# A change to a kernel

A Trainium2 kernel in raw Bass. Each change is traced through the code before it is run; then its result is given, and at the end why.

## The inputs

From the reference program:

~~~python
D_MODEL = 1024
BATCH = 1
SEQ = 256
DEPTH = 2
HEAD_DIM = 64
N_HEADS_A = D_MODEL // (2 * HEAD_DIM)
N_HEADS_B = D_MODEL // (2 * HEAD_DIM)
N_HEADS_C = D_MODEL // (2 * HEAD_DIM)
A_WIDTH = N_HEADS_A * HEAD_DIM
B_WIDTH = N_HEADS_B * HEAD_DIM
HYB_IN = 3 * A_WIDTH + 3 * B_WIDTH + N_HEADS_B
DIFF_QK = 2 * N_HEADS_C * HEAD_DIM
DIFF_V = N_HEADS_C * 2 * HEAD_DIM
D_FF = 2816
CONV_WIDTH = 3
ROPE_THETA = 10000.0
DILATED_PATTERNS = ((128, 1), (512, 4), (2048, 16))
BLOCK_Q = 128
NORM_EPS = 1e-6
SUBLN_EPS = 1e-5
N_EVEN = (DEPTH + 1) // 2
N_ODD = DEPTH // 2
CHUNK = 64
Q_BLOCK = 128
EPS = 1e-6
A_HEADS = 8
A_NOPE = 64
A_ROPE = 32
A_VDIM = 64
A_QLORA = 256
A_KVLORA = 128
B_HEADS = 4
B_DIM = 64
POOL_WINDOWS = (2, 4, 8, 16)
POOL_CH = 64
A_WIDTH_2 = A_HEADS * A_VDIM
B_WIDTH_2 = B_HEADS * B_DIM
C_WIDTH = len(POOL_WINDOWS) * POOL_CH
D_MIX = A_WIDTH_2 + B_WIDTH_2 + C_WIDTH
A_IN = A_QLORA + A_KVLORA + A_ROPE
B_IN = 3 * B_WIDTH_2
D_IN = A_IN + B_IN + C_WIDTH
def setup_inputs(seed=0):
    out = dict(first_inputs(seed))
    for name, value in second_inputs(seed + 1).items():
        if name != "x":
            out[name + "_2"] = value
    return out
def setup_inputs(seed=0):
    import zlib
    import numpy as np
    out = dict(_drawn_inputs(seed))
    spreads = {}
    factors = {'q_norm_g_2': 5.3,
     'kv_norm_g_2': 3.049,
     'final_g_2': 21.821,
     'pool_scale_2': 2.824,
     'b_group_2': 15.222}
    for name, (base, spread) in spreads.items():
        noise = np.random.default_rng([zlib.crc32(name.encode()), seed]).standard_normal(out[name].shape)
        drawn = base * np.exp(spread * noise) if base else spread * noise
        out[name] = __import__('jax').numpy.asarray(drawn.astype(out[name].dtype))
    for name, factor in factors.items():
        out[name] = (out[name] * factor).astype(out[name].dtype)
    return out
~~~

## The kernel

This version passes the check below. Parts that the changes do not touch are left out, as marked.

~~~python
import math
import numpy as np
import concourse.bass as bass
from concourse import mybir
from contextlib import ExitStack
F32 = mybir.dt.float32
F32R = mybir.dt.float32r
ALU = mybir.AluOpType
ACT = mybir.ActivationFunctionType
AX = mybir.AxisListType
P = 128
S = 256
NT = S // P
D = 1024
KT = D // P
HD = 64
# ... lines 17 to 19 left out
NE = 32
NG = 4
EG = NE // NG
DE = 256
LAYERS = 2
CH = 2048
RING = 3
AHEAD = 2
NEG = -1e30
# ... lines 29 to 51 left out
CAP = 64
NPAIR = NE // 2
NQUAD = NE // 4
LANES = NE // 2
# ... lines 56 to 82 left out
    at, out = 0, {}
# ... lines 84 to 87 left out
SMALL, SMALL_N = _columns([
# ... lines 89 to 91 left out
CONST, CONST_N = _columns([
# ... lines 93 to 99 left out
T_TILES = [8, 8, 8, 8, 8, 8] + [8, 3, 8, 8] * LAYERS
T_BASE = [sum(T_TILES[:q]) for q in range(len(T_TILES) + 1)]
# ... lines 102 to 107 left out
def t_layer(l, j):
    return 6 + 4 * l + j
def build(nc, x, stream, router, small, const, fgain, out):
    es = ExitStack()
    with es:
        def sb(name, shape, dt=F32):
            return es.enter_context(nc.sbuf_tensor(name, shape, dt))
        def sem(name):
# ... lines 116 to 124 left out
        xh = sb("x_high", [P, KT, S], F32R)
        xl = sb("x_low", [P, KT, S], F32R)
# ... lines 127 to 160 left out
        sml = sb("small_sb", [P, SMALL_N])
# ... lines 162 to 175 left out
        f_w = [s[:, i * S:(i + 1) * S] for s, i in ((spare_c, 1), (spare_c, 2), (spare_s, 0), (spare_s, 1),
                                                    (spare_c, 0), (spare_s, 2))]
        rope_flat, stick_flat = (a[:, :, :].rearrange("p t d -> p (t d)") for a in (rope_a, sT))
# ... lines 179 to 187 stand in the diff
            return nc.alloc_sbuf_tensor_at(name, shape, dt, offset=at)
        half_at = [[(ring_at if i < 9 else ch_at - 9 * 4 * CH) + (2 * i + half) * 2 * CH for half in range(2)] for i in range(12)]
        half_at += [[tok_at, tok_at + 2 * CH], [probs_at + 4 * CH, qk_tok_at], [fg_at, rope_a_at]]
        half_at += [[rope_b_at, probs_at + 2 * CH], [xh_at + 4 * CH, xh_at + 6 * CH]]
        slot = [[over(f"expert_part{i}_{half}", [P, CH // 2], F32, half_at[i][half]) for half in range(2)]
                for i in range(SLOTS)]
        over_chunk = [over(f"overflow_chunk{j}", [P, CH], F32, half_at[RING + j][0]) for j in range(3)]
        tok_high = over("tok_high", [P, NT, D], F32R, v_at)
        tok_low = over("tok_low", [P, NT, D], F32R, gh_at)
        kept = over("routing_kept", [P, NT * (LANES + NE)], F32, c_tok_at + 4 * (2 * P + NT * (P + 2 * NE)))
        pos, share_over = kept[:, 0:NT * LANES], kept[:, NT * LANES:]
        xg = [over(f"slots_x{i}", [P, KT, 4 * CAP], F32, xh_at + i * 4 * KT * 4 * CAP) for i in range(2)]
        pick = over("pick", [P, 2, NT, 4 * CAP], F32R, probs_at)
        spread = over("spread", [P, 3, NT, P], F32R, sm_at)
        ys_high = over("result_high", [P, D], F32R, rope_b_at)
        ys_low = over("result_low", [P, D], F32R, probs_at + 2 * CH)
        hidT = over("hid_turned", [P, 2, P], F32, c_tok_at)
        turner = over("turner", [P, NT, P + 2 * NE], F32R, c_tok_at + 4 * 2 * P)
# ... lines 206 to 212 stand in the diff
        B = [es.enter_context(nc.psum_tensor(f"bank{i}", [P, 512], F32)) for i in range(8)]
        x_in = [sem(f"x_in{t}") for t in range(NT)]
        head_in, const_in, small_in, fg_in, out_done = map(sem, (
            "const_head_in", "const_in", "small_in", "fg_in", "out_done"))
        half_in = [[sem(f"chunk_in{i}_{part}") for part in range(2)] for i in range(RING)]
        w_high, w_low, chunk_used = map(sem, ("w_high_ready", "w_low_ready", "chunk_used"))
        ssq_ready, rstd_ready, tok_ready = map(sem, ("ssq_ready", "rstd_ready", "tok_ready"))
        pool_step = sem("pool_step")
        t_done, t_high, t_low = map(sem, ("t_done", "t_high_ready", "t_low_ready"))
        h_ready, bank_done = sem("h_ready"), sem("bank_done")
        dve_step, act_step = sem("dve_step"), sem("act_step")
        qk_tok_ready, qk_tr, qkT_ready, v_ready = map(sem, ("qk_tok_ready", "qk_transposed", "qkT_ready", "v_ready"))
        rows_done, fmask_ready = sem("forget_rows_done"), sem("forget_mask_ready")
        f_z, f_neg, f_ln, negc_ready = map(sem, ("forget_z_ready", "forget_neg_ready", "forget_ln_ready", "neg_c_ready"))
        s_done, nm_ready, p_ready, p_tr, pT_ready, pv_done, o_done = map(sem, (
            "scores_done", "neg_max_ready", "probs_ready", "probs_transposed", "probsT_ready", "pv_done", "o_done"))
        hss_ready, hrs_ready, lam_sum, lam_exp = map(sem, ("head_ssq_ready", "head_rstd_ready", "lam_sum", "lam_exp"))
        conv_init, conv_ready, silu_ready, hid_ready, g_high, g_low = map(sem, (
            "conv_init", "conv_ready", "silu_ready", "hid_ready", "hid_high_ready", "hid_low_ready"))
        m_silu, m_hid, m_tr, m_turned = map(sem, (
            "expert_silu_ready", "expert_hid_ready", "expert_hid_transposed", "expert_hid_turned"))
        zero_ready = sem("zero_ready")
        slot_in = [[sem(f"expert_part_in{i}_{half}") for half in range(2)] for i in range(SLOTS)]
        part_used = sem("expert_part_used")
        lanes_ready, place_done, pick_ready, turner_ready, spread_done, spread_ready, comb_ready, route_ready = map(sem, (
            "lanes_ready", "places_done", "pick_ready", "turner_ready", "spread_done", "spread_ready", "combine_ready",
            "route_ready"))
        tok_high_ready, tok_low_ready, gx_done, x_even, x_odd = map(sem, (
            "tok_high_ready", "tok_low_ready", "slots_gathered", "slots_even_ready", "slots_odd_ready"))
        ys_half_done, ys_high_ready, ys_ready, sc_done = map(sem, (
            "result_half_done", "result_high_ready", "result_ready", "scatter_done"))
        over_turn = [sem(f"overflow_turn{l}") for l in range(LAYERS)]
        over_in = [sem(f"overflow_chunk_in{l}") for l in range(LAYERS)]
        c_ssq_ready, c_rstd_ready, c_tok_ready, mla_group, mla_q_copied = map(sem, (
            "c_ssq_ready", "c_rstd_ready", "c_tok_ready", "mla_group_done", "mla_q_copied"))
        z_done, na_ready, nexp_ready, ln_ready, sp_ready, cum_done, d_ready, a_ready, spv_done = map(sem, (
            "stick_z_done", "stick_na_ready", "stick_exp_ready", "stick_ln_ready", "stick_sp_ready", "stick_cum_done",
            "stick_d_ready", "stick_a_ready", "stick_pv_done"))
# ... lines 251 to 258 stand in the diff
            return con[:, lo + a:hi if b is None else lo + b]
        def ps(name, a=0, b=None):
            lo, hi = SMALL[name]
            return sml[:, lo + a:hi if b is None else lo + b]
        ident = cs("ident")
        @block.sync
        def _(sync):
# ... lines 266 to 271 left out
            sync.dma_start(sml[:, :], small).then_inc(small_in, 16)
# ... lines 273 to 287 left out
            def load_part(l, i):
# ... lines 289 to 291 left out
                elif at == ONCE_SLOTS_X:
                    sync.wait_ge(r_products, l + 1)
                elif at == ONCE_RESULT:
                    sync.wait_ge(pv_done, 32 + 8 * (l + 1))
                elif at == 14:
                    sync.wait_ge(router_low, l + 1)
# ... lines 298 to 310 left out
                for half in range(2):
                    c, lo = part_source(l, i, half)
                    sync.dma_start(slot[at][half][:, :], stream[c][:, lo:lo + CH // 2]).then_inc(slot_in[at][half], 16)
# ... lines 314 to 328 left out
            def link(ins):
                step[0] += 1
                ins.then_inc(pool_step, 1)
                pool.wait_ge(pool_step, step[0])
# ... lines 333 to 371 left out
        def _(act):
            step = [0]
            norm = [0]
            def link(ins):
                step[0] += 1
                ins.then_inc(act_step, 1)
                act.wait_ge(act_step, step[0])
# ... lines 379 to 398 left out
            def high(q, dst, gain, free):
# ... lines 400 to 418 left out
            def softmaxes(first, heads, between=None):
                for a in heads:
# ... lines 421 to 423 left out
                    for t, lo, hi in ((0, 0, 128), (1, 128, 384)):
                        ins = nc.scalar.activation(pr[:, a % 2, lo:hi], sm[:, a % 2, lo:hi], ACT.Exp,
                                                   bias=nmax[:, a, t:t + 1], scale=-1.0,
# ... lines 427 to 557 left out
            nc.scalar.activation(f_w[0], B[2][0:8, 0:S], ACT.Identity,
                                 bias=sml[0:8, SMALL["b_f"][0]:SMALL["b_f"][1]]).then_inc(f_z, 1)
# ... lines 560 to 584 left out
            for l in range(LAYERS):
# ... lines 586 to 605 left out
                def mla_plain(i, at, with_v):
# ... lines 607 to 609 left out
                    for t in range(NT):
                        src = B[first + t][:, 0:512 if with_v else 384].rearrange("p (a d) -> p a d", a=4)
                        if with_v:
                            nc.scalar.activation(v[:, t, 256 * (i % 2):256 * (i % 2) + 256].rearrange("p (a d) -> p a d", a=4),
                                                 src[:, :, HD:2 * HD], ACT.Copy).then_inc(v_ready, 1)
                        nc.scalar.activation(mla_tok[i % 2][:, t, :].rearrange("p (a d) -> p a d", a=4)[:, :, 0:HD],
                                             src[:, :, 0:HD], ACT.Copy).then_inc(mla_q_copied, 1)
# ... lines 617 to 629 left out
                def other_mixers(a):
                    if a == 2:
                        act.wait_ge(pool_d, l + 1)
                        for j in range(2):
                            ins = nc.scalar.activation(dT[:, 2 * j:2 * j + 2, :],
                                                       B[6 + j][0:HD, :].rearrange("p (g s) -> p g s", g=2), ACT.Copy)
                        ins.then_inc(pool_dT, 1)
                softmaxes(32 + 8 * l, range(2, 8), other_mixers)
                split(c0 + C_OUT2)
                split(c0 + C_OUT2 + 1)
# ... lines 640 to 647 stand in the diff
                for t in range(NT):
                    nc.scalar.activation(tok_high[:, t, :], tok[:, t, :], ACT.Copy).then_inc(tok_high_ready, 1)
                act.wait_ge(r_sub, l + 1)
                nc.scalar.activation(rw[:, 2, 0:8], rw[:, 1, 0:8], ACT.Exp).then_inc(r_exp, 1)
# ... lines 652 to 654 left out
        def _(dve):
            step = [0]
            tt, ts, stt = nc.vector.tensor_tensor, nc.vector.tensor_scalar, nc.vector.scalar_tensor_tensor
            def link(ins):
                step[0] += 1
                ins.then_inc(dve_step, 1)
                dve.wait_ge(dve_step, step[0])
            def split(c, off=0):
# ... lines 663 to 666 left out
                for half in range(2):
                    cols = slice(half * n, half * n + n)
                    dve.wait_ge(w_high, off * (2 * RING) + (2 * c + half + 1))
                    tt(wl[:, u, cols], raw[:, u, cols], wh[:, u, cols].bitcast(F32), ALU.subtract).then_inc(w_low, 1)
# ... lines 671 to 673 left out
            def normed(n):
                dve.wait_ge(rstd_ready, 2 * n + 1)
                ts(tok[:, 0, :], h[:, 0, :], rstd[:, 0:1], None, ALU.mult).then_inc(tok_ready, 1)
                dve.wait_ge(rstd_ready, 2 * n + 2)
                for half in range(2):
                    cols = slice(half * 512, half * 512 + 512)
                    ts(tok[:, 1, cols], h[:, 1, cols], rstd[:, 1:2], None, ALU.mult).then_inc(tok_ready, 1)
            def low(q, dst, hi, gain):
                for k in range(T_TILES[q]):
                    b, at = t_place(k)
                    dve.wait_ge(t_high, T_BASE[q] + k + 1)
                    stt(dst[:, k, :], B[4 + b][:, at * S:at * S + S], gain(k), hi[:, k, :].bitcast(F32),
                        ALU.mult, ALU.subtract).then_inc(t_low, 1)
            def one(k):
                return cs("ones", 0, 1)
            def rope(n, c, banks, cos, sin):
                dve.wait_ge(chunk_used, c + 1)
                for t in range(NT):
                    src = B[banks + t][:, :].rearrange("p (a d) -> p a d", a=8)
# ... lines 693 to 701 left out
                    tt(qk_tok[:, t, :], rope_a[:, t, :], rope_b[:, t, :], ALU.add).then_inc(qk_tok_ready, 1)
# ... lines 703 to 709 left out
            def attention(first, n, masks, scale, dv, diff, between=None, score_bank=0, turned_bank=6):
# ... lines 711 to 731 left out
                def outputs(a):
# ... lines 733 to 736 left out
                    for t in range(NT):
                        z = B[4 + a % 2][:, t * dv:(t + 1) * dv]
                        col = (a // 2 if diff else a) * dv
# ... lines 740 to 771 left out
            def add_bank(t, half, c):
# ... lines 773 to 778 left out
                tt(h[:, t, cols], h[:, t, cols], B[2 * half + t][:, :], ALU.add).then_inc(h_ready, 1)
# ... lines 780 to 787 left out
            def glu(l):
                c0 = C_FFN[l]
                cw = SMALL["conv_w"][0] + l * 3 * FT
                def tile(f, fi, u, buf):
# ... lines 792 to 802 left out
                    tt(gl[:, buf, u, :], hid[:, u, :], gh[:, buf, u, :].bitcast(F32), ALU.subtract).then_inc(g_low, 1)
# ... lines 804 to 818 left out
                for t, half in ((0, 0), (0, 1), (1, 0), (1, 1)):
                    add_bank(t, half, c if t and half else None)
            def route(l):
# ... lines 822 to 872 stand in the diff
                dve.wait_ge(r_exp2, l + 1)
                link(ts(col(19), col(13), 1.0, None, ALU.add))
# ... lines 875 to 894 stand in the diff
                    dve.wait_ge(gx_done, 4 * (l * NG + g) + j + 1)
                    gain = ps("norm2_g", l * KT + 2 * j, l * KT + 2 * j + 2).unsqueeze(2).broadcast_to([P, 2, 4 * CAP])
                    tt(xg[g % 2][:, 2 * j:2 * j + 2, :], bank[:, :].rearrange("p (k s) -> p k s", k=2), gain,
                       ALU.mult).then_inc(x_odd, 1)
                def combined(q):
                    dve.wait_ge(spread_ready, q0 + q + 1)
                    turned = B[1 if q else 2][:, 0:NT * (P + 2 * NE)].rearrange("p (t n) -> p t n", t=NT)
# ... lines 902 to 906 left out
                def add():
                    for half in range(2):
                        dve.wait_ge(sc_done, 2 * (q0 + NQUAD) - 1 + half)
                        for t in range(NT):
                            cols = slice(half * 512, half * 512 + 512)
                            tt(h[:, t, cols], h[:, t, cols], B[4 + 2 * half + t][:, :], ALU.add)
                route(l)
                for j in (1, 3):
                    slots_odd(0, j, B[4 + j])
# ... lines 916 to 922 stand in the diff
                    lane_experts(share), ALU.is_gt, ALU.mult)
                nc.vector.tensor_copy(route_i[:, 0:1], rw[:, 0, 0:1]).then_inc(route_ready, 1)
                for p in range(NPAIR):
# ... lines 926 to 928 left out
                    stt(m_hidden[:, :], m_gate[:, :], comb[:, p:p + 1], B[0][:, DE:2 * DE], ALU.mult, ALU.mult).then_inc(m_hid, 1)
# ... lines 930 to 933 left out
                    for half in range(2 * (p % 2)):
                        dve.wait_ge(ys_high_ready, 2 * (q0 + q) + half + 1)
                        cols = slice(half * 512, (half + 1) * 512)
                        tt(ys_low[:, cols], B[2 + half][:, :], ys_high[:, cols].bitcast(F32), ALU.subtract).then_inc(ys_ready, 1)
# ... lines 938 to 942 left out
                with dve.If(overflow):
# ... lines 944 to 950 left out
                    dve.wait_ge(turn_is, 3 + 12 * NE)
                    for half in range(2):
                        for t in range(NT):
                            cols = slice(half * 512, half * 512 + 512)
                            ins = tt(h[:, t, cols], h[:, t, cols], B[4 + 2 * half + t][:, :], ALU.add)
                    ins.then_inc(turn_is, 1)
                    dve.wait_ge(turn_is, 4 + 12 * NE)
                nc.vector.engine_nop().then_inc(h_ready, 4)
            def gained(n, ready):
                dve.wait_ge(fg_in, 16 * ready)
                for t in range(NT):
# ... lines 962 to 967 stand in the diff
            split(C_FB)
            dve.wait_ge(head_in, 16)
            dve.wait_ge(small_in, 16)
            low(T_L0, xl, xh, lambda k: ps("attn_g", k, k + 1))
            split(1)
            split(AHEAD)
            for j in range(2):
                lo = SMALL["lam"][0] + 2 * j * HD
# ... lines 976 to 981 stand in the diff
            link(ts(f_w[4], f_w[0], -1.0, 0.0, ALU.mult, ALU.max))
            dve.wait_ge(f_ln, 1)
            dve.wait_ge(f_neg, 1)
            link(tt(f_w[5], f_w[4], f_w[3], ALU.add))
            link(nc.vector.memset(f_w[2], 1.0))
            nc.vector.tensor_tensor_scan(f_w[4], f_w[2], f_w[5], 0.0, ALU.mult, ALU.add)\
                .then_inc(negc_ready, 1)
            def forget_masks(first):
                for i in range(first, first + 4):
# ... lines 991 to 994 left out
                    tt(forget_mask[i][:, P:384], rows, cs("causal", P, 384), ALU.add).then_inc(fmask_ready, 1)
# ... lines 996 to 1040 left out
            for l in range(LAYERS):
# ... lines 1042 to 1051 left out
                for t in range(NT):
# ... lines 1053 to 1058 left out
                    tt(kr_tok[:, t, :], rope_a[:, t, 0:32], rope_b[:, t, 0:32], ALU.add).then_inc(c_tok_ready, 1)
                scaled(n, c0 + 3, 2, [(0, 256, HD ** -0.5), (256, 512, 1.0)])
                low(t_layer(l, 1), cl, ch, lambda k: ps("c_g", l * 3 + k, l * 3 + k + 1))
                def stick_masked(first):
                    for i in range(first, first + 2):
                        dve.wait_ge(z_done, 4 * l + i + 1)
                        link(tt(zm[:, i, :], B[4 + i % 2][:, 0:384], cs("strict"), ALU.add))
                        stt(sw[:, i, :], zm[:, i, :], -1.0, zm[:, i, :], ALU.mult, ALU.min).then_inc(na_ready, 1)
                def mla_rotated(i):
                    first = MLA_BANKS[i]
                    for t in range(NT):
                        dve.wait_ge(mla_q_copied, 8 * l + 2 * i + t + 1)
                        src = B[first + t][:, 0:384].rearrange("p (a d) -> p a d", a=4)
# ... lines 1072 to 1086 left out
                def stick_minus(first):
                    for i in range(first, first + 2):
                        dve.wait_ge(cum_done, 4 * l + i + 1)
                        tt(zm[:, i, :], zm[:, i, :], B[4 + i % 2][:, 0:384], ALU.subtract).then_inc(d_ready, 1)
# ... lines 1091 to 1096 left out
                for i in range(4):
                    dve.wait_ge(ln_ready, 4 * l + i + 1)
                    stt(sw[:, i, :], zm[:, i, :], 0.0, sw[:, i, :], ALU.max, ALU.add).then_inc(sp_ready, 1)
# ... lines 1100 to 1110 left out
                start, rest = attention(32 + 8 * l, 8, lambda a: cs("chunked"), MLA_SCALE, HD, False, other_outputs, 2, 0)
                start()
                rest()
                nc.vector.engine_nop().then_inc(tok_ready, 2)
                split(c0 + C_OUT2)
# ... lines 1116 to 1122 stand in the diff
                moe(l)
            gained(9, 2)
        @block.tensor
        def _(pe):
            mm = nc.tensor.matmul
            def product(o, ah, al, bh, bl, start, stop, **kw):
                mm(o, ah, bh, start=start, stop=False, **kw)
# ... lines 1130 to 1133 left out
            def group(c0, n, banks, width, q=None, done=None):
                kt = KT // n
                for j in range(n):
                    u = (c0 + j) % RING
                    for t in range(NT):
                        for kk in range(kt):
                            k = j * kt + kk
                            if t == 0 and kk % (kt // 2) == 0:
                                low_half(c0 + j, kk // (kt // 2))
                            if q is not None and t == 0:
                                pe.wait_ge(t_low, T_BASE[q] + k + 1)
                            ins = product(banks[t], xh[:, k, t * P:(t + 1) * P], xl[:, k, t * P:(t + 1) * P],
                                          wh[:, u, kk * width:(kk + 1) * width], wl[:, u, kk * width:(kk + 1) * width],
                                          k == 0, k == KT - 1)
                        if done is not None and j == n - 1 and t < NT - 1:
                            ins.then_inc(done, 1)
                    ins.then_inc(chunk_used, 1)
                    yield j
            def narrow(high, low, width, o, q):
                for k in range(KT):
                    lo = k * width
                    pe.wait_ge(t_low, T_BASE[q] + k + 1)
                    ins = product(o[0:width, 0:S], high[:, lo:lo + width], low[:, lo:lo + width], xh[:, k, :], xl[:, k, :],
                                  k == 0, k == KT - 1)
                return ins
# ... lines 1159 to 1175 left out
            def transposes(q, src, need, nk=KT, sem=None):
                pe.wait_ge(tok_ready if sem is None else sem, need)
# ... lines 1178 to 1183 left out
            def ready(q):
                pe.wait_ge(t_low, T_BASE[q + 1])
# ... lines 1186 to 1222 left out
            def attention(first, n, operands, v_of, dv, between=None, score_bank=0, turned_bank=6):
# ... lines 1224 to 1238 left out
                def values(a):
# ... lines 1240 to 1246 left out
                    mm(z[:, dv:2 * dv], pt[:, 2 * P:3 * P], v_of(a, 1), start=False, stop=True).then_inc(pv_done, 1)
# ... lines 1248 to 1265 left out
            def down(c, off, buf, last, first=False):
                u = c % RING
                for t in range(NT):
                    for half in range(2):
                        for k in range(2):
                            if t == 0 and half == 0:
                                low_half(c, k, off)
                            lo = k * D + half * 512
# ... lines 1274 to 1279 left out
            def glu(l):
                c0 = C_FFN[l]
                f0 = l * FT
                def up(fi, u, c, off, q=None):
# ... lines 1284 to 1286 left out
                    for g in range(2):
                        for k in range(KT):
                            if g == 0 and k % (KT // 2) == 0:
                                low_half(c, k // (KT // 2), off)
                            lo = k * 2 * P + g * P
                            if q is not None and g == 0:
                                pe.wait_ge(t_low, T_BASE[q] + max(k, 2) + 1)
# ... lines 1294 to 1311 left out
            def moe(l):
# ... lines 1313 to 1315 left out
                def gather(g, j, o, sources):
                    for kk in range(2):
                        k = 2 * j + kk
                        for src in sources:
                            for t in range(NT):
                                ins = mm(o[:, kk * 4 * CAP:(kk + 1) * 4 * CAP], src[:, t, k * P:(k + 1) * P],
                                         pick[:, g % 2, t, :], start=kk == 0 and t == 0 and src is tok_high,
                                         stop=t == NT - 1 and src is tok_low, skip_group_check=True)
# ... lines 1324 to 1330 stand in the diff
                    pe.wait_ge(comb_ready, q0 + q + 1)
                    gather(g, j, B[1], (tok_high, tok_low)).then_inc(gx_done, 1)
# ... lines 1333 to 1339 stand in the diff
                    w = P + 2 * NE
                    for t in range(NT):
                        ins = mm(B[1 if q else 2][:, t * w:(t + 1) * w], pick[:, q // 2 % 2, t, (q % 2) * P:(q % 2 + 1) * P],
                                 turner[:, t, :], start=True, stop=True)
                    ins.then_inc(spread_done, 1)
                def up(p):
                    n = 4 * (l * NG + p // 4 + 1)
# ... lines 1347 to 1391 left out
                def scatter(q, half):
                    pe.wait_ge(ys_ready, 2 * (q0 + q) + half + 1)
                    cols = slice(half * 512, (half + 1) * 512)
                    for t in range(NT):
                        o, to_tokens = B[4 + 2 * half + t][:, :], spread[:, q % 3, t, :]
                        mm(o, to_tokens, ys_high[:, cols], start=q == 0, stop=False, skip_group_check=True)
                        ins = mm(o, to_tokens, ys_low[:, cols], start=False, stop=q == NQUAD - 1, skip_group_check=True)
                    ins.then_inc(sc_done, 1)
                def clear_sums():
                    for half in range(4):
                        for j in range(4):
                            mm(B[4 + half][:, j * P:(j + 1) * P], zero[:, :], zero[:, :], start=True, stop=False,
# ... lines 1404 to 1419 stand in the diff
                pe.wait_ge(turner_ready, l + 1)
                spreads(0, 4 * l * NG)
# ... lines 1422 to 1437 left out
                with pe.If(overflow):
# ... lines 1439 to 1450 left out
                    with pe.Fori(0, NE) as e:
                        pe.wait_ge(over_in[l], e * 48 + 48)
                        for t in range(NT):
# ... lines 1454 to 1464 left out
                            for half in range(2):
                                for k in range(2):
                                    lo = k * D + half * 512
# ... lines 1468 to 1478 left out
            narrow(wh[:, C_FB, :], wl[:, C_FB, :], 8, B[2], T_L0).then_inc(chunk_used, 1)
# ... lines 1480 to 1500 left out
            for l in range(LAYERS):
# ... lines 1502 to 1532 left out
                def latent_q(g):
                    u = (c0 + C_UQ) % RING
                    for t in range(NT):
                        for k in range(2):
                            if g == 0 and t == 0:
                                low_half(c0 + C_UQ, k)
                            lo = k * 768 + g * 384
# ... lines 1540 to 1543 left out
                def latent_kv(g):
# ... lines 1545 to 1547 left out
                    for t in range(NT):
                        lo = g * 512
# ... lines 1550 to 1566 left out
                def other_mixers(a):
                    if a == 0:
                        pe.wait_ge(qkT_ready, 2 * (n + 5))
                        for g in range(4):
                            o = B[6 + g // 2][0:HD, (g % 2) * S:(g % 2 + 1) * S]
                            col = 768 + g * HD
                            mm(o, v[:, 0, col:col + HD], cs("pool", g * 384, g * 384 + S), start=True, stop=False,
                               skip_group_check=True)
# ... lines 1575 to 1577 left out
                    if a == 3:
                        pe.wait_ge(pool_dT, l + 1)
                        for t in range(NT):
                            for g in range(4):
                                lo = SMALL["pool_w"][0] + (l * 4 + g) * HD
# ... lines 1583 to 1586 left out
                        for i in range(4):
                            pe.wait_ge(a_ready, 4 * l + i + 1)
                            lo, col = i * HD, 512 + i * HD
# ... lines 1590 to 1603 left out
                rest()
                transposes(t_layer(l, 2), tok, tokens_ready())
                out_projection(c0 + C_OUT2, t_layer(l, 2))
# ... lines 1607 to 1617 stand in the diff
            sync.wait_ge(part_used, LAYER_PARTS + last_part(14) + 1)
            sync.dma_start(fg[:, :], fgain[1]).then_inc(fg_in, 16)
            for t in range(NT):
# ... lines 1621 to 1623 left out
def _constants():
    f = np.float32
    con = np.zeros((P, CONST_N), f)
    def put(name, a):
        lo, hi = CONST[name]
# ... lines 1629 to 1664 left out
    put("iota", np.tile(np.arange(8, dtype=f), (P, 1)))
    put("iota64", np.tile(np.arange(8, dtype=f) - 64, (P, 1)))
    put("minus_half", np.full((P, 16), -0.5, f))
    put("before", (i[:, None] < i[None, :]).astype(f))
    put("slot", np.tile(np.arange(P, dtype=f), (P, 1)))
# ... lines 1670 to 1673 left out
def _stream(a):
# ... lines 1675 to 1681 left out
        for lo, hi in groups:
# ... lines 1683 to 1697 left out
    for l in range(LAYERS):
# ... lines 1699 to 1709 left out
        for e in range(NE):
            gate, up, down = (a[k][l, e // EG, e % EG] for k in ("w_gate_2", "w_up_2", "w_down_2"))
            both = np.concatenate([tiles(gate), tiles(up)], axis=2)
# ... lines 1713 to 1720 left out
def _small(a):
    small = np.zeros((P, SMALL_N), np.float32)
    def put(name, part):
        lo, hi = SMALL[name]
# ... lines 1725 to 1758 left out
~~~

## The check

Each version is built for the chip and then run in the instruction-level simulator with its race detector on. The run must end, and the outputs must be finite and agree with the reference within bounds. A version can fail by a data race, a semaphore race, a deadlock, NaN or inf, wrong values, a read of memory that it has not written, or a refusal by the build. The simulator fills memory that was never written with NaN and refuses most reads of bytes that still belong to an earlier tile.

## Change 1, to the kernel above

~~~diff
--- before.py
+++ after.py
@@ -179,9 +179,9 @@
         forget_mask = [zm[:, i, :] for i in range(4)] + [a[:, i * 384:(i + 1) * 384] for a in (rope_flat, stick_flat) for i in range(2)]
         spare_q = qk_tok[:, :, :].rearrange("p t d -> p (t d)")
         rw = spare_q[:, 0:384].rearrange("p (j n) -> p j n", j=24)
-        rbig = spare_q[:, 512:512 + NT * NE].rearrange("p (t n) -> p t n", t=NT)
         rl = spare_q[:, 384:384 + NT * (NG + NE)].rearrange("p (t n) -> p t n", t=NT)
-        rT = spare_q[0:NG + NE, 640:640 + S]
+        second_log, same, rank, hot = (spare_q[:, at:at + NT * NE] for at in (512, 640, 704, 768))
+        hots = spare_q[:, 768:768 + 2 * NT * NE]
         lanes, share = spare_q[:, 576:576 + NT * LANES], spare_q[:, 960:960 + NT * NE]
         comb = sb("combine", [P, NPAIR])
         def over(name, shape, dt, at):
@@ -206,7 +206,9 @@
         m_gate = over("expert_gate", [P, DE], F32, sT_at + 8 * DE)
         m_hidden = over("expert_hid", [P, DE], F32, sT_at + 12 * DE)
         router_raw = rope_a[:, 1, P:P + KT * (NG + NE)]
-        router_wh, router_wl = (sb(f"router_{n}", [P, KT * (NG + NE)], F32R) for n in ("high", "low"))
+        router_w = sb("router_parts", [P, 2, KT * (NG + NE)], F32R)
+        router_wh, router_wl = router_w[:, 0, :], router_w[:, 1, :]
+        runs = sb("runs", [P, NT * NE + NT * NG])
         route_f = sb("route_values", [P, 32])
         route_i = sb("route_integers", [P, 32], mybir.dt.int32)
         zero = sb("zero", [P, P], F32R)
@@ -251,8 +253,8 @@
         pool_d, pool_dT, pool_y = map(sem, ("pool_d_done", "pool_dT_ready", "pool_y_done"))
         router_in, router_high, router_low = map(sem, ("router_in", "router_high_ready", "router_low_ready"))
         r_products = sem("router_products_done")
-        r_biased, r_done, r_sub, r_exp, r_dif, r_exp2 = map(sem, (
-            "router_biased", "router_done", "router_sub_ready", "router_exp_ready", "router_dif_ready", "router_exp2_ready"))
+        r_sub, r_exp, r_dif, r_exp2 = map(sem, (
+            "router_sub_ready", "router_exp_ready", "router_dif_ready", "router_exp2_ready"))
         block = es.enter_context(nc.Block())
         def cs(name, a=0, b=None):
             lo, hi = CONST[name]
@@ -640,8 +642,8 @@
                 high(t_layer(l, 2), xh, one, c0 + C_OUT2)
                 act.wait_ge(router_in, 16 * (l + 1))
                 if l:
-                    act.wait_ge(r_done, l)
-                nc.scalar.activation(router_wh[:, :], router_raw, ACT.Copy).then_inc(router_high, 1)
+                    act.wait_ge(r_products, l)
+                nc.scalar.activation(router_wh, router_raw, ACT.Copy).then_inc(router_high, 1)
                 plain(c0 + C_OUT2, 2)
                 rms(6 + 2 * l, True)
                 high(t_layer(l, 3), xh, lambda k: ps("norm2_g", l * KT + k, l * KT + k + 1), c0 + C_MOE)
@@ -822,51 +824,52 @@
                 A3 = lambda j, n: rw[:, j, 0:NT * n].rearrange("p (t e) -> p t e", t=NT)
                 col = lambda j: rw[:, j, 0:NT]
                 wide = lambda j, n: col(j).unsqueeze(2).broadcast_to([P, NT, n])
-                io = lambda name, n: cs(name, 0, n).unsqueeze(1).broadcast_to([P, NT, n])
                 by_token = lambda a: a.rearrange("p (t e) -> p t e", t=NT)
-                by_group = lambda a: a.rearrange("p (t g e) -> p t g e", t=NT, g=NG)
-                groups = lambda j: A3(j, NG).unsqueeze(3).broadcast_to([P, NT, NG, EG])
-                inner = lambda j: A3(j, EG).unsqueeze(2).broadcast_to([P, NT, NG, EG])
-                def one_hot(src, best, eq, at, dst, n):
-                    link(tt(A3(eq, n), src, wide(best, n), ALU.is_equal))
-                    link(stt(A3(eq, n), A3(eq, n), -64.0, io("iota", n), ALU.mult, ALU.add))
-                    link(nc.vector.tensor_reduce(col(at), A3(eq, n), AX.X, ALU.min))
-                    return tt(A3(dst, n), io("iota64", n), wide(at, n), ALU.is_equal)
+                by_expert = lambda a: a.rearrange("p (g e) -> p g e", e=EG)
+                group = lambda j: rw[:, j, 0:NT * NG]
+                each = lambda j, n: group(j).unsqueeze(2).broadcast_to([P, NT * NG, n])
+                runs_e, runs_g = runs[:, 0:NT * NE], runs[:, NT * NE:]
+                second_hot = hots[:, NT * NE:]
+                same_g, rank_g, hot_g = group(3), group(4), group(5)
                 def token_low(t):
                     dve.wait_ge(tok_high_ready, NT * l + t + 1)
                     tt(tok_low[:, t, :], tok[:, t, :], tok_high[:, t, :].bitcast(F32), ALU.subtract).then_inc(tok_low_ready, 1)
                 nc.vector.tensor_copy(turner[:, :, 0:P], ident.unsqueeze(1).broadcast_to([P, NT, P]))
                 dve.wait_ge(r_products, l + 1)
                 n = NG + NE
-                bias = sml[0:n, SMALL["router_b"][0] + l:SMALL["router_b"][0] + l + 1]
-                ts(rT, B[0][0:n, 0:S], bias, None, ALU.add).then_inc(r_biased, 1)
+                link(nc.vector.tensor_reduce(rl, B[0][:, 0:2 * NT * n].rearrange("p (t x n) -> p t n x", t=NT, x=2), AX.X, ALU.add))
+                g_log = rl[:, :, 0:NG]
+                e_log = rl[:, :, NG:].rearrange("p t (g e) -> p t g e", g=NG)
+                by_log = lambda a: a.rearrange("p (t g e) -> p t g e", t=NT, g=NG)
+                each_log = lambda j: A3(j, NG).unsqueeze(3).broadcast_to([P, NT, NG, EG])
+                nc.vector.tensor_reduce(col(0), g_log, AX.X, ALU.max)
+                link(nc.vector.tensor_reduce(A3(8, NG), e_log, AX.X, ALU.max))
+                tt(A3(3, NG), g_log, wide(0, NG), ALU.is_equal)
+                link(tt(by_log(same), e_log, each_log(8), ALU.is_equal))
+                nc.vector.tensor_tensor_scan(rank_g, runs_g, same_g, 0.0, ALU.mult, ALU.add)
+                link(nc.vector.tensor_tensor_scan(rank, runs_e, same, 0.0, ALU.mult, ALU.add))
+                stt(hot_g, rank_g, 1.0, same_g, ALU.is_equal, ALU.mult)
+                link(stt(hot, rank, 1.0, same, ALU.is_equal, ALU.mult))
+                tt(A3(1, NG), g_log, wide(0, NG), ALU.subtract).then_inc(r_sub, 1)
+                link(stt(by_log(second_log), by_log(hot), NEG, e_log, ALU.mult, ALU.add))
+                link(nc.vector.tensor_reduce(group(9), by_expert(second_log), AX.X, ALU.max))
+                link(tt(by_expert(same), by_expert(second_log), each(9, EG), ALU.is_equal))
+                link(nc.vector.tensor_tensor_scan(rank, runs_e, same, 0.0, ALU.mult, ALU.add))
+                link(stt(second_hot, rank, 1.0, same, ALU.is_equal, ALU.mult))
+                both = hots.rearrange("p (j m x) -> p m j x", j=2, x=2)
+                lane = rw[:, 19:21, :].rearrange("p a n -> p (a n)")
+                link(nc.vector.tensor_reduce(lane, both, AX.XY, ALU.max))
+                tt(lanes.rearrange("p (g e) -> p g e", e=EG // 2), lane.rearrange("p (g e) -> p g e", e=EG // 2),
+                   each(5, EG // 2), ALU.mult).then_inc(lanes_ready, 1)
                 token_low(0)
-                dve.wait_ge(r_done, l + 1)
-                link(nc.vector.tensor_copy(rl, B[0][:, S:S + NT * n].rearrange("p (t n) -> p t n", t=NT)))
-                g_log = rl[:, :, 0:NG]
-                link(nc.vector.tensor_reduce(col(0), g_log, AX.X, ALU.max))
-                link(one_hot(g_log, 0, 3, 4, 5, NG))
-                tt(A3(1, NG), g_log, wide(0, NG), ALU.subtract).then_inc(r_sub, 1)
-                big = rbig[:, :, :].rearrange("p t (g e) -> p t g e", g=NG)
-                link(tt(big, rl[:, :, NG:].rearrange("p t (g e) -> p t g e", g=NG), groups(5), ALU.mult))
-                link(nc.vector.tensor_reduce(A3(8, EG), rbig[:, :, :].rearrange("p t (g e) -> p t e g", g=NG), AX.X, ALU.add))
-                link(nc.vector.tensor_reduce(col(9), A3(8, EG), AX.X, ALU.max))
-                link(one_hot(A3(8, EG), 9, 3, 4, 10, EG))
-                link(stt(A3(11, EG), A3(10, EG), NEG, A3(8, EG), ALU.mult, ALU.add))
-                link(nc.vector.tensor_reduce(col(14), A3(11, EG), AX.X, ALU.max))
-                tt(col(12), col(14), col(9), ALU.subtract).then_inc(r_dif, 1)
-                link(one_hot(A3(11, EG), 14, 15, 16, 17, EG))
-                both = rw[:, 10:18:7, 0:NT * EG].rearrange("p j (t e x) -> p t e j x", t=NT, x=2)
-                lane = A3(19, EG // 2)
-                link(nc.vector.tensor_reduce(lane, both, AX.XY, ALU.max))
-                half = [P, NT, NG, EG // 2]
-                tt(lanes.rearrange("p (t g e) -> p t g e", t=NT, g=NG), A3(5, NG).unsqueeze(3).broadcast_to(half),
-                   lane.unsqueeze(2).broadcast_to(half), ALU.mult).then_inc(lanes_ready, 1)
-                token_low(1)
                 dve.wait_ge(lanes_ready, l + 1)
-                dve.wait_ge(place_done, l + 1)
+                dve.wait_ge(place_done, 2 * l + 1)
                 link(stt(pos, B[1][:, 0:NT * LANES], 1.0, lanes, ALU.add, ALU.mult))
                 picks(0)
+                link(tt(group(10), group(9), group(8), ALU.subtract))
+                link(tt(group(11), group(10), hot_g, ALU.mult))
+                nc.vector.tensor_reduce(col(12), A3(11, NG), AX.X, ALU.add).then_inc(r_dif, 1)
+                token_low(1)
                 dve.wait_ge(r_exp, l + 1)
                 link(nc.vector.tensor_reduce(col(18), A3(2, NG), AX.X, ALU.add))
                 link(nc.vector.reciprocal(col(18), col(18)))
@@ -875,20 +878,20 @@
                 link(nc.vector.reciprocal(col(19), col(19)))
                 link(tt(col(20), col(19), col(18), ALU.mult))
                 link(tt(col(21), col(20), col(13), ALU.mult))
-                tt(A3(22, EG), A3(10, EG), wide(20, EG), ALU.mult)
-                link(tt(A3(23, EG), A3(17, EG), wide(21, EG), ALU.mult))
-                link(tt(A3(22, EG), A3(22, EG), A3(23, EG), ALU.add))
-                link(tt(by_group(share), groups(5), inner(22), ALU.mult))
+                tt(A3(22, NG), A3(5, NG), wide(20, NG), ALU.mult)
+                link(tt(A3(23, NG), A3(5, NG), wide(21, NG), ALU.mult))
+                tt(by_expert(same), by_expert(hot), each(22, EG), ALU.mult)
+                link(tt(by_expert(rank), by_expert(second_hot), each(23, EG), ALU.mult))
+                link(tt(share, same, rank, ALU.add))
                 parts = [turner[:, :, P:].rearrange("p t (e x) -> p t e x", x=2)[:, :, :, x] for x in range(2)]
                 link(nc.vector.tensor_copy(parts[0], by_token(share)))
                 tt(parts[1], by_token(share), parts[0].bitcast(F32), ALU.subtract).then_inc(turner_ready, 1)
             def picks(g):
                 for t in range(NT):
                     lo = t * LANES + 4 * g
-                    ins = tt(pick[:, g % 2, t, :].rearrange("p (e j) -> p e j", e=4),
-                             cs("slot", 1, CAP + 1).unsqueeze(1).broadcast_to([P, 4, CAP]),
-                             pos[:, lo:lo + 4].unsqueeze(2).broadcast_to([P, 4, CAP]), ALU.is_equal)
-                ins.then_inc(pick_ready, 1)
+                    tt(pick[:, g % 2, t, :].rearrange("p (e j) -> p e j", e=4),
+                       cs("slot", 1, CAP + 1).unsqueeze(1).broadcast_to([P, 4, CAP]),
+                       pos[:, lo:lo + 4].unsqueeze(2).broadcast_to([P, 4, CAP]), ALU.is_equal).then_inc(pick_ready, 1)
             def moe(l):
                 p0, q0 = l * NPAIR, l * NQUAD
                 def slots_odd(g, j, bank):
@@ -916,7 +919,8 @@
                 combined(0)
                 picks(1)
                 f = route_f
-                link(ts(f[:, 0:LANES], B[1][:, NT * LANES:(NT + 1) * LANES], float(CAP), None, ALU.is_gt))
+                dve.wait_ge(place_done, 2 * l + 2)
+                link(ts(f[:, 0:LANES], B[3][:, 0:LANES], float(CAP), None, ALU.is_gt))
                 link(nc.vector.tensor_reduce(rw[:, 0, 0:1], f[:, 0:LANES], AX.X, ALU.max))
                 lane_experts = lambda a: a.rearrange("p (j x) -> p j x", x=2)
                 stt(lane_experts(share_over), pos.unsqueeze(2).broadcast_to([P, NT * LANES, 2]), float(CAP),
@@ -962,6 +966,7 @@
                     dve.wait_ge(rstd_ready, 2 * n + t + 1)
                     stt(h[:, t, :], h[:, t, :], rstd[:, t:t + 1], fg[:, :], ALU.mult, ALU.mult).then_inc(h_ready, 2)
             nc.vector.memset(zero[:, :].bitcast(F32), 0.0).then_inc(zero_ready, 1)
+            nc.vector.memset(runs[:, :], 1.0)
             for t in range(NT):
                 dve.wait_ge(x_in[t], 16)
             normed(0)
@@ -976,6 +981,9 @@
                 link(nc.vector.tensor_tensor_reduce(lamw[:, :], sml[:, lo:lo + HD], sml[:, lo + HD:lo + 2 * HD], 1.0, 0.0,
                                                     ALU.mult, ALU.add, lamb[:, j:j + 1]))
             ts(gain_sub[:, :], ps("subln"), 1.0 - LAM_INIT, None, ALU.mult).then_inc(lam_sum, 1)
+            for at, n in ((0, NT * NE), (NT * NE, NT * NG)):
+                step_n = (EG, NG)[at > 0]
+                nc.vector.memset(runs[:, at:at + n].rearrange("p (g e) -> p g e", e=step_n)[:, :, 0:1], 0.0)
             dve.wait_ge(const_in, 16)
             dve.wait_ge(f_z, 1)
             stt(f_w[1], f_w[0], -1.0, f_w[0], ALU.mult, ALU.min).then_inc(f_neg, 1)
@@ -1116,7 +1124,7 @@
                 low(t_layer(l, 2), xl, xh, one)
                 split(c0 + C_OUT2 + 1)
                 dve.wait_ge(router_high, l + 1)
-                tt(router_wl[:, :], router_raw, router_wh[:, :].bitcast(F32), ALU.subtract).then_inc(router_low, 1)
+                tt(router_wl, router_raw, router_wh.bitcast(F32), ALU.subtract).then_inc(router_low, 1)
                 out_projection(c0 + C_OUT2, False)
                 normed(6 + 2 * l)
                 low(t_layer(l, 3), xl, xh, lambda k: ps("norm2_g", l * KT + k, l * KT + k + 1))
@@ -1324,7 +1332,7 @@
                     return ins
                 def next_slots(g, j, q):
                     n = 4 * (l * NG + g) + j
-                    pe.wait_ge(pick_ready, l * NG + g + 1)
+                    pe.wait_ge(pick_ready, NT * (l * NG + g + 1))
                     pe.wait_ge(x_even, (n + 1) // 2)
                     pe.wait_ge(x_odd, n // 2)
                     pe.wait_ge(spread_ready, q0 + q + 1)
@@ -1333,7 +1341,7 @@
                 def spreads(q, lumps):
                     pe.wait_ge(x_even, (lumps + 1) // 2)
                     pe.wait_ge(x_odd, lumps // 2)
-                    pe.wait_ge(pick_ready, l * NG + q // 2 + 1)
+                    pe.wait_ge(pick_ready, NT * (l * NG + q // 2 + 1))
                     if q:
                         pe.wait_ge(spread_ready, q0 + q)
                         pe.wait_ge(comb_ready, q0 + q)
@@ -1404,16 +1412,18 @@
                                skip_group_check=True)
                 pe.wait_ge(lanes_ready, l + 1)
                 chosen = [lanes[:, t * LANES:(t + 1) * LANES] for t in range(NT)]
-                o = [B[1][:, i * LANES:(i + 1) * LANES] for i in range(3)]
-                mm(o[0], cs("before"), chosen[0], start=True, stop=True)
-                mm(o[1], cs("ones"), chosen[0], start=True, stop=False)
-                mm(o[1], cs("before"), chosen[1], start=False, stop=True)
-                mm(o[2], cs("ones"), chosen[0], start=True, stop=False)
-                mm(o[2], cs("ones"), chosen[1], start=False, stop=True).then_inc(place_done, 1)
-                pe.wait_ge(pick_ready, l * NG + 1)
+                total = B[3][:, 0:LANES]
+                mm(B[1][:, 0:NT * LANES], cs("before"), lanes, start=True, stop=False, skip_group_check=True)
+                mm(B[1][:, LANES:NT * LANES], cs("ones"), chosen[0], start=False, stop=True, skip_group_check=True)\
+                    .then_inc(place_done, 1)
+                mm(total, cs("ones"), chosen[0], start=True, stop=False, skip_group_check=True)
+                mm(total, cs("ones"), chosen[1], start=False, stop=True, skip_group_check=True).then_inc(place_done, 1)
                 pe.wait_ge(tok_high_ready, NT * (l + 1))
-                for j in range(4):
-                    gather(0, j, B[4 + j], (tok_high,))
+                for t in range(NT):
+                    pe.wait_ge(pick_ready, NT * l * NG + t + 1)
+                    for k in range(KT):
+                        mm(B[4 + k // 2][:, (k % 2) * S:(k % 2 + 1) * S], tok_high[:, t, k * P:(k + 1) * P], pick[:, 0, t, :],
+                           start=k % 2 == 0 and t == 0, stop=False, skip_group_check=True)
                 pe.wait_ge(tok_low_ready, NT * (l + 1))
                 for j in range(4):
                     gather(0, j, B[4 + j], (tok_low,)).then_inc(gx_done, 1)
@@ -1607,11 +1617,20 @@
                 normed_transposes(t_layer(l, 3))
                 n = NG + NE
                 pe.wait_ge(router_low, l + 1)
-                narrow(router_wh, router_wl, n, B[0], t_layer(l, 3)).then_inc(r_products, 1)
-                pe.wait_ge(r_biased, l + 1)
+                bias = sml[0:n, SMALL["router_b"][0] + l:SMALL["router_b"][0] + l + 1].broadcast_to([n, P])
                 for t in range(NT):
-                    ins = nc.tensor.transpose(B[0][:, S + t * n:S + (t + 1) * n], rT[:, t * P:(t + 1) * P], ident[0:n, 0:n])
-                ins.then_inc(r_done, 1)
+                    mm(B[0][:, 2 * t * n:(2 * t + 1) * n], bias, ident[0:n, 0:n], start=t == 0, stop=False,
+                       skip_group_check=True)
+                for k in range(KT):
+                    pe.wait_ge(t_low, T_BASE[t_layer(l, 3)] + k + 1)
+                    both = router_w[:, :, k * n:(k + 1) * n]
+                    for t in range(NT):
+                        lo = 2 * t * n
+                        mm(B[0][:, lo:lo + 2 * n], xh[:, k, t * P:(t + 1) * P], both, start=False, stop=False,
+                           skip_group_check=True)
+                        ins = mm(B[0][:, lo:lo + n], xl[:, k, t * P:(t + 1) * P], both[:, 0, :], start=False, stop=k == KT - 1,
+                                 skip_group_check=True)
+                ins.then_inc(r_products, 1)
                 moe(l)
         @block.sync
         def _(sync):
~~~

### Trace

1. Hunks in order.
 - `rbig` and `rT` go; `second_log` 512:576, `same` 640:704, `rank` 704:768, `hot` 768:832 and `hots` 768:896 enter `spare_q`.
 - `router_w` replaces two tensors; `runs` [P,72] is new.
 - `r_biased` and `r_done` go; ACT waits `r_products` instead.
 - `route` selects by running counts over all groups.
 - `share` is rebuilt; `picks` increments `pick_ready` per token.
 - The lane total moves from B[1] to B[3], behind a second `place_done`.
 - `runs` gets two memsets.
 - PE `pick_ready` thresholds are scaled by NT.
 - The place products and first gather are reordered.
 - Router products now land token-major in B[0].

2. Do the columns of `spare_q` collide? `rw` is 0:384, `rl` 384:456, `second_log` 512:576, `lanes` 576:608, `same` 640:704, `rank` 704:768, `hots` 768:896, `share` 960:1024. All disjoint. Inside `rw`, `group(j)` takes 8 of 16 columns, and `lane` takes all of rows 19 and 20. `col(19)` and `col(20)` are rewritten only after the `lanes` product, whose semaphore `dve.wait_ge(lanes_ready, l + 1)` the same engine waits on. Disjoint or ordered.

3. Is `runs` right? The first memset writes 1.0 to all 72 columns. The second, for `at`=0, has step 8 and zeroes 0, 8, ..., 56; for `at`=64 it has step 4 and zeroes 64 and 68. Linked Vector steps such as the `lamw` reductions stand between the memsets, and many more before the first scan. The scan computes state = runs*state + same, so it restarts at each (token, group) of 8, or each token of 4. The inclusive count equals 1 at the first tie, and multiplying by `same` keeps only that element. The selection matches the former first-index choice.

4. Who may be reading B[0] when the bias product writes it, now ahead of any `t_low` wait in that block? Earlier readers are the `add_bank` additions, which stand in `out_projection` before `normed(6 + 2 * l)` on the Vector queue. `normed_transposes` precedes on PE and needs `tok_ready` data produced after them. The bank is free.

5. Are the has-written bits right in B[0]? n=36. t=0 bias: columns 0:36, start=True, M=128, so the bits of the whole bank are cleared on all quadrants and 0:36 set. t=1 bias: 72:108 clear, overwrite. k=0, t=0: `xh` by `both` gives 72 columns; 0:36 adds, 36:72 overwrites, and `xl` by high adds to 0:36. k=0, t=1: 72:108 adds, 108:144 overwrites. k=3 and k=7 add everywhere. The Trainium skill states that first_mm clears a 2 KiB bank by quadrants and later writes overwrite where the bit is clear. Vector sums x over the two 36-wide parts: bias + hh + lh + hl, the same three products. The bias stationary operand is [36,128] broadcast and `ident[0:36,0:36]` moves, giving b[e] on every token. Values agree.

6. Are the operands legal? `both` is [P,2,36] float32r, 72 elements for a 72-column output: two free dimensions. The bias pair is float32 on both sides. `sml` and `ident` were loaded before Vector's `small_in` and `head_in` waits, which precede everything that feeds this PE point. `e_log` operands have three free dimensions; the replaced `tt(big, ...)` had as many, and its `both` reduction had four. No illegal operand appears.

7. Do unlinked writes in `route` reach readers? `col(0)` is followed by a linked reduce of row 8 before `wide(0)` is read. `A3(3)` is followed by the linked `same`; `rank_g` by the linked `rank`; `hot_g` by the linked `hot`; `A3(22)` by the linked `A3(23)`; the new `same` by the linked `rank`. Each wait is on a later instruction of the same strict-FIFO queue. Rewriting `same` and `rank` follows linked readers. Ordered.

8. Are the weights right? group(10) = second − first per group, group(11) masks by `hot_g`, and the sum gives `col(12)`, which increments `r_dif`. `col(20)` and `col(21)` multiply `hot_g` into rows 22 and 23, then `hot` and `second_hot`. Unselected groups become 0. NEG times hot leaves the other entries intact, and each group's second maximum is finite. `lane` is the maximum over choice and expert pair for 32 lanes; masked per group it is [P,8,4]. Correct.

9. Place products: B[1] 0:32 = before·lanes, start=True; then columns 16:32 add ones·chosen0, bits set. The total is in B[3] 0:16. `place_done` reaches 1, 2 in layer 0 and 3, 4 in layer 1; Vector waits 2l+1 then 2l+2. While Vector reads B[1], PE writes B[3], a different bank. Could PE overwrite B[3] before Vector reads the total? B[3] next carries expert results (`B[2 + half]`), which require `m_hid`, issued after `route_ready` in Vector order; the spreads use B[2] and B[1]. The PE loop itself is left out, but the dependence on the hidden product holds. Earlier B[3] readers are `add_bank`, ordered as in step 4.

10. `pick_ready`: layer 0 picks(0) gives 1, 2; picks(1) 3, 4; the last 8. Layer 1 starts at 9. The PE gather waits 8l+t+1: 1, 2, then 9, 10. `next_slots` g=1 waits 4; `spreads` q=7 waits 8. Gather t=0, k=0 starts B[4] at 0:256; k=1 overwrites 256:512 on clear bits; k=7 goes to B[7] 256:512. t=1 adds, then the tok_low pass has no start and increments `gx_done` four times. B[4] to B[7] were released by all `t_low` waits inside the router products.

11. Is there a cycle? Vector waits for `place_done`, which needs only `lanes_ready`. `token_low` needs ACT's `tok_high`, issued before ACT waits `r_sub`. `r_sub` is signalled before any of these; `r_dif` follows picks(0) without needing ACT's exponent. PE waits `tok_low_ready` for t=1, which Vector gives before its `r_exp` wait. No cycle.

12. Are `router_wh` rewrites in layer 1 safe? ACT waits `r_products` ≥ 1, incremented by the last product of layer 0; matmuls complete in order. Vector's low part waits `router_high`. The expert load over `xl` waits the same counter, and the last `xl`/`xh` reads precede it. Closed. Growth is 288 bytes per partition.

13. No fault was found. The riskiest new access is the total in B[3], read late by Vector; it closes because results reach B[3] only after `m_hid`, which follows `dve.wait_ge(place_done, 2 * l + 2)` and its read. Left over is the builder's view of a 3-D moving operand against a flat output, where no printed line objects. The forecast is a pass.

Verdict before the run: it passes the check (chance of passing: 80 in 100).

### Result

The version passed the check. It also gave the right result on a Trainium2 chip.

## Why change 1 passed

A near version failed with a data race:

~~~text
PsumBankConflict: PSUM bank conflict (core 0): DVE READ(bank1) and the earlier PE WRITE(bank1) both use PSUM bank 1, partitions 0-31, and nothing orders them: the earlier instruction is PE instruction #4376 and engine DVE is only synchronized with PE instructions through #4374.
Prior Instruction I-9434 :  PE Matmult out=[dt.float32@bank1_set+32:[[512, 128], [1, 16]]] in=[dt.float32@qk_tok_set+592:[[1024, 128], [1, 16]], dt.float32@const_sb_set+128:[[4412, 128], [1, 128]]] start_tensor_calc=False stop_tensor_calc=True tile_size=(128, 128) tile_position=(0, 0)  update:S[places_done]++1
[cut]
~~~

From that version to this one:

~~~diff
--- before.py
+++ after.py
@@ -921,5 +921,5 @@
                 f = route_f
                 dve.wait_ge(place_done, 2 * l + 2)
-                link(ts(f[:, 0:LANES], B[1][:, NT * LANES:(NT + 1) * LANES], float(CAP), None, ALU.is_gt))
+                link(ts(f[:, 0:LANES], B[3][:, 0:LANES], float(CAP), None, ALU.is_gt))
                 link(nc.vector.tensor_reduce(rw[:, 0, 0:1], f[:, 0:LANES], AX.X, ALU.max))
                 lane_experts = lambda a: a.rearrange("p (j x) -> p j x", x=2)
@@ -1413,5 +1413,5 @@
                 pe.wait_ge(lanes_ready, l + 1)
                 chosen = [lanes[:, t * LANES:(t + 1) * LANES] for t in range(NT)]
-                total = B[1][:, NT * LANES:(NT + 1) * LANES]
+                total = B[3][:, 0:LANES]
                 mm(B[1][:, 0:NT * LANES], cs("before"), lanes, start=True, stop=False, skip_group_check=True)
                 mm(B[1][:, LANES:NT * LANES], cs("ones"), chosen[0], start=False, stop=True, skip_group_check=True)\
~~~

The likeliest break is PE still writing a PSUM bank that Vector has begun to read. Vector waits `dve.wait_ge(place_done, 2 * l + 1)`, met by the second of four place products, and then reads `B[1][:, 0:NT * LANES]` for `pos`. The two total products come after that increment, so nothing orders them against this read. What keeps it safe is `total = B[3][:, 0:LANES]`: another bank, read only after `dve.wait_ge(place_done, 2 * l + 2)`.

The near version kept the total in `B[1][:, NT * LANES:(NT + 1) * LANES]`. Its message names a PE write to bank1 at +32, 16 columns wide, carrying `S[places_done]++1`: the last total product, PE instruction #4376. Vector was synchronized only through #4374, the product that makes the first increment. The read is not printed in full; it is likely the `pos` read. Columns 32:48 do not overlap 0:32, so sharing the bank is enough.

The deciding rule is in the PSUM page of the Trainium skill and in the message: two engines on the same bank and 32-partition quadrant must be ordered, whatever the columns. By that page such a collision raises an error on trn2. The near version on a chip: not run.

The old kernel also held all three results in B[1], but incremented `place_done` only after the last product.

The trace in hindsight. The forecast was right. Step 9 decided it: "While Vector reads B[1], PE writes B[3], a different bank." That is the very pair the near version's message reports when both use bank 1. The thresholds of step 10 recount: 4 for `next_slots` at g=1, 8 for `spreads` at q=7, 9 and 10 at layer 1. Step 12's 288 bytes is 72 float32 values.

Step 9's claim about later B[3] writes rests partly on the left-out PE loop, as it says; step 4 leans on the partly omitted `add_bank` and `normed_transposes`. The pass settles step 13's doubt about the 3-D moving operand for the builder, and the chip run gave the right result.

To carry over. When one completion increment is split so that a reader starts earlier, list the PE products issued after the first increment and check that none that is not ordered after the read writes the PSUM bank being read, even at disjoint columns in the same partitions.
